# A change to a kernel

A Trainium2 kernel in raw Bass. Each change is traced through the code before it is run; then its result is given, and at the end why.

## The inputs

From the reference program:

~~~python
D_MODEL = 1024
BATCH = 1
SEQ = 512
DEPTH = 2
N_MIXERS = 2
N_RWKV_LAYERS = (DEPTH + N_MIXERS - 1) // N_MIXERS
N_DIFF_LAYERS = DEPTH // N_MIXERS
NORM_EPS = 1e-6
RW_HEAD = 64
RW_HEADS = D_MODEL // RW_HEAD
RW_WIDTH = RW_HEADS * RW_HEAD
RW_N_PROJ = 4
RW_N_MIX = 6
DECAY_LORA = max(32, int(round(1.8 * D_MODEL ** 0.5 / 32)) * 32)
ICLR_LORA = max(32, int(round(1.8 * D_MODEL ** 0.5 / 32)) * 32)
GN_EPS = 64e-5
DA_HEADS = 8
DA_QK_DIM = D_MODEL // DA_HEADS // 2
DA_V_DIM = 2 * DA_QK_DIM
DA_WIDTH = DA_HEADS * DA_V_DIM
DA_SUBLN_EPS = 1e-5
ROPE_THETA = 10000.0
Q_BLOCK = 128
PLE_DIM = 256
N_A_LAYERS = DEPTH // 2
N_B_LAYERS = DEPTH - N_A_LAYERS
CONV_WIDTH = 3
N_HEADS = 8
HEAD_DIM = 64
ATT_WIDTH = N_HEADS * HEAD_DIM
RMS_EPS = 1e-6
_drawn_inputs = setup_inputs
def setup_inputs(seed=0):
    out = dict(first_inputs(seed))
    for name, value in second_inputs(seed + 1).items():
        if name != "x":
            out[name + "_2"] = value
    return out
def setup_inputs(seed=0):
    import zlib
    import numpy as np
    out = dict(_drawn_inputs(seed))
    spreads = {}
    factors = {'rw_w1': 8.0,
     'rw_w2': 8.0,
     'rw_ln_b': 4.214,
     'da_lq1': 5.644,
     'da_lk1': 8.0,
     'da_lq2': 4.533,
     'da_lk2': 7.668,
     'pe_norm': 3.185,
     'norm_kv_2': 8.0,
     'norm_b_2': 7.831,
     'norm_f_2': 2.868}
    for name, (base, spread) in spreads.items():
        noise = np.random.default_rng([zlib.crc32(name.encode()), seed]).standard_normal(out[name].shape)
        drawn = base * np.exp(spread * noise) if base else spread * noise
        out[name] = __import__('jax').numpy.asarray(drawn.astype(out[name].dtype))
    for name, factor in factors.items():
        out[name] = (out[name] * factor).astype(out[name].dtype)
    return out
~~~

## The kernel

This version passes the check below. Parts that the changes do not touch are left out, as marked.

~~~python
import math
from contextlib import ExitStack
import numpy as np
import concourse.bass as bass
from concourse import mybir
P = 128
F32 = mybir.dt.float32
F32R = mybir.dt.float32r
ALU = mybir.AluOpType
ACT = mybir.ActivationFunctionType
AX = mybir.AxisListType
TOK = 512
DM = 1024
NT = DM // P
# ... lines 15 to 20 stand in the diff
SLOT = DM
NEG = -1.0e30
DECAY = math.exp(-0.5)
LAMBDA_INIT = 0.8 - 0.6 * math.exp(-0.3)
QK_SCALE = CH ** -0.5
NORM_EPS, GN_EPS, SUB_EPS = 1e-6, 64e-5, 1e-5
(G_RW, MU_R, MU_K, MU_V, MU_G, MU_W, MU_A, W0, A0, K_K, K_A, R_K, LN_W, LN_B, G_DA,
 G_PE0, G_PE1, G_FIRST, G_CONV, CONV0, CONV1, CONV2, G_KV, G_B, G_LAST, SUBLN) = range(26)
PARAM_ROWS = SUBLN * NT + 1
PRM_DMAS = 19
# ... lines 31 to 37 stand in the diff
CONST_W = _at
def constant_tables():
    q, k = np.meshgrid(np.arange(P), np.arange(P), indexing="ij")
    half = (q // CH) == (k // CH)
    s, t = np.arange(P)[:, None] % CH, np.arange(CH)[None, :]
    head_of = np.zeros((P, NT, HEADS))
    tile_of = np.zeros((P, NT, NT))
    for j in range(NT):
        tile_of[:, j, j] = 1.0
        for p in range(P):
# ... lines 48 to 54 stand in the diff
    head_rows = np.ascontiguousarray(head_of.transpose(2, 1, 0)).astype(np.float32)
    tile_rows = np.ascontiguousarray(tile_of.transpose(2, 1, 0)).astype(np.float32)
    freq = (1.0 / (10000.0 ** (np.arange(0, CH, 2, dtype=np.float32) / np.float32(CH)))).astype(np.float32)
    ang = (np.arange(TOK, dtype=np.float32)[:, None] * freq[None, :]).astype(np.float32)
    ang = np.concatenate([ang, ang], axis=1)
    sign = np.where(np.arange(CH) < CH // 2, -1.0, 1.0)
    cos = np.tile(np.cos(ang).T, (2, 1))
    sin = np.tile((np.sin(ang) * sign[None, :]).T, (2, 1))
    rope = np.stack([cos, sin], axis=1).astype(np.float32)
    keep = np.ones((P, TOK), np.float32)
    keep[:, ::CH] = 0.0
    return {"consts": consts, "head_rows": head_rows, "tile_rows": tile_rows,
            "rope_table": np.ascontiguousarray(rope), "keep": keep}
RUN_PLE = (0, 0)
RUN_K, RUN_R, RUN_V, RUN_GATE = (4, 16), (12, 24), (20, 32), (28, 40)
RUN_RWO, RUN_PE0 = (36, 48), (44, 56)
# ... lines 71 to 73 left out
RUN_CO, RUN_KV, RUN_QG, RUN_BO = (132, 144), (140, 152), (148, 160), (156, 168)
SLOTS, OUTS = 160, 176
# ... lines 76 to 80 left out
class Clock:
    def __init__(self, eng, sem):
        self.eng, self.sem, self.n, self.trip = eng, sem, 0, None
# ... lines 84 to 89 left out
    def step(self, ins):
        ins.then_inc(self.sem, 1)
        self.n += 1
        self.eng.wait_ge(self.sem, self.n if self.trip is None else self.trip * self.per + self.n)
def row(buf, j):
    return buf[:, j, :] if isinstance(j, int) else buf[:, bass.ds(j, 1), :]
def emit(nc, ctx, a, out):
    base = (nc.sbuf_base + 31) // 32 * 32
    at = [0]
    def place(name, shape, dtype, offset):
        size = int(np.prod(shape[1:])) * 4
        assert base + offset + size <= nc.sbuf_usable_end, (name, offset + size)
        return nc.alloc_sbuf_tensor_at("b_" + name, list(shape), dtype, offset=base + offset)
# ... lines 103 to 109 left out
    WRAW = resident("w_raw", [P, 4, NT, P])
    WHI = resident("w_hi", [P, 2, NT, P], F32R)
    WLO = resident("w_lo", [P, 2, NT, P], F32R)
    a_at = at[0]
# ... lines 114 to 121 left out
    def phase(entries, start=0):
        o, made = arena + start, []
        for name, shape in entries:
            made.append(place(name, shape, F32, o))
            o += (int(np.prod(shape[1:])) * 4 + 31) // 32 * 32
        return made
    H, DX, KT, RT, KH, NB, TMP, HEADROWS, KEEP, RK, PC = phase([
        ("h_t", [P, NT, TOK + 1]), ("dx", [P, NT, TOK]), ("k_tilde", [P, NT, TOK]), ("r_tilde", [P, NT, TOK]),
        ("k_hat", [P, NT, TOK]), ("n_b", [P, NT, TOK]), ("rw_tmp", [P, 4, TOK]), ("head_rows", [HEADS, NT, P]),
        ("keep_state", [P, TOK]), ("head_sums", [HEADS, TOK]),
        ("chunk_decay", [P, NC, NT])])
    h_size = NT * (TOK + 1) * 4
    kt_at, rt_at, kh_at, nb_at = (h_size + (1 + n) * FULL for n in range(4))
    LW1 = place("lora_w1", [P, 2, NT, LORA], F32, a_at + FULL + FULL // 2)
    LW2 = place("lora_w2", [LORA, 2, DM], F32, a_at + FULL // 2)
    (XROWS,) = phase([("x_rows", [P, TT, DM])], kh_at)
    PROWS, PRMROWS = phase([("p_rows", [P, 2, TT, PLE]), ("prm_rows", [P, 2, P])], nb_at)
    (PLEOUT,) = phase([("ple_out", [P, 4, TOK])], rt_at)
    (GT,) = phase([("gate_t", [P, NT, TOK])])
    (YT,) = phase([("y_t", [P, NT, TOK])], h_size)
    (PROB,) = phase([("problems", [P, CH, CH])], h_size)
    NBX, KTX, KHX, KRC, VTX, TTX, KS, VX, AKX, RC, WX, UX, STX = phase([
        ("nb_x", [P, 2, NT, P]), ("kt_x", [P, 2, NT, P]), ("kh_x", [P, 2, NT, P]), ("kr_c", [P, 2, NT, 2, CH]),
# ... lines 145 to 161 stand in the diff
        ("sq_t", [P, HT4, TOK]), ("sk_t", [P, HT4, TOK]), ("sv_rows", [P, TT, TOK]), ("sg_t", [P, HT4, TOK]),
        ("sv_stage", [P, 2, TOK]), ("sq_head", [P, 2, TOK]), ("sk_head", [P, 2, TOK]), ("sv_head", [P, 2, TT, P]),
        ("z_abs", [P, 2, 2, TOK]), ("softplus", [P, 2, 2, TOK]), ("suffix", [P, 2, 2, TOK]),
        ("weights", [P, 2, 2, TOK]), ("weights_t", [P, 2, 2, TOK])])
    FT, OROWS = phase([("final_t", [P, 2, TOK]), ("out_rows", [P, TT, DM])])
    PS = ctx.enter_context(nc.psum_tensor("banks", [P, 8, TOK], F32))
    BANK = [PS[:, n, :] for n in range(8)]
    made = {}
    def sem(name):
        if name not in made:
            made[name] = ctx.enter_context(nc.semaphore(name))
        return made[name]
# ... lines 174 to 177 left out
    D_KT, D_RT, D_KH, D_NB, D_VT = (dram("d_" + n, [NC, P, NT, CH]) for n in ("kt", "rt", "kh", "nb", "vt"))
    D_A, D_T = (dram("d_" + n, [NC, NT, 2, CH, CH]) for n in ("a", "t"))
    def cst(name):
        lo, hi = CONST_COLS[name]
        return CST[:, lo:hi]
    IDENT, ONES = cst("ident"), cst("ones")
# ... lines 184 to 195 left out
    def _(sp):
        def weights(tensor, g0, groups, col0=0, width=P, kt=NT):
            src = tensor.rearrange("(k p) n -> p k n", p=P)
            def four(trip):
                for u in range(4):
                    if g0 >= 4:
                        sp.wait_ge(sem("lo_done"), trip * 4 + (g0 + u - 3))
# ... lines 203 to 230 left out
        with sp.Fori(0, NC) as c:
            for src, dst in ((KT, D_KT), (RT, D_RT), (KH, D_KH), (NB, D_NB)):
                sp.dma_start(dst[bass.ds(c, 1)].rearrange("c p j t -> p (c j) t"),
                             src[:, :, bass.ds(c * CH, CH)]).then_inc(sem("spilled"), 16)
        weights(win, RUN_GATE[0], 2, 3 * DM)
        weights(a["rw_w_out"][0], RUN_RWO[0], 1)
        sp.wait_ge(sem("spilled"), 16 * 4 * NC)
        sp.wait_ge(sem("zeroed"), 5)
        with sp.Fori(0, NC // 2) as i:
            for b in range(2):
                c = i * 2 + b
                sp.wait_ge(sem("a_mm"), c + 1)
                sp.dma_start(KTC[:, b], D_KT[bass.ds(c, 1)].rearrange("c p j t -> p (c j) t")).then_inc(sem(f"a_in{b}"), 16)
                for h in range(2):
                    sp.dma_start(NBX[h * CH:(h + 1) * CH, b, :, h * CH:(h + 1) * CH],
                                 D_NB[bass.ds(c, 1), h * CH:(h + 1) * CH].rearrange("c p j t -> p (c j) t")
                                 ).then_inc(sem(f"a_in{b}"), 16)
        for b in range(2):
            sp.wait_ge(sem(f"a_out{b}"), 16 * NC + 32)
        sp.dma_start(PROB[:, :, :], D_A.rearrange("c j h s t -> (c j h) s t")).then_inc(sem("prob_in"), 16)
# ... lines 251 to 256 stand in the diff
                sp.wait_ge(sem("y_mm"), c + 1)
                got = sem(f"chunk_in{b}")
                for h in range(2):
                    hp = slice(h * CH, (h + 1) * CH)
# ... lines 261 to 268 stand in the diff
        sp.wait_ge(sem("y_done"), NC + 1)
        sp.wait_ge(sem("state_done"), 2 * NC + 2)
        sp.dma_start(BVT[:, :, :], D_BV.rearrange("j p t -> p j t")).then_inc(sem("gn_in"), 16)
        sp.dma_start(HEADROWS2[:, :, :], a["head_rows"]).then_inc(sem("gn_in"), 16)
        weights(a["rw_w_out"][0], RUN_RWO[0] + 4, 1, DM // 2)
        weights(a["pe_w_gate"][0], RUN_PE0[0], 1)
        sp.wait_ge(sem("act_ready"), A_RWO + NT)
        sp.dma_start(PP[:, :, :], D_PLE[0].rearrange("j p t -> p j t")).then_inc(sem("pp_in"), 16)
        sp.dma_start(ROPE[:, :, :], a["rope_table"]).then_inc(sem("da_in"), 16)
        sp.dma_start(TILEROWS[:, :, :], a["tile_rows"]).then_inc(sem("da_in"), 16)
        for n, name in enumerate(("da_lq1", "da_lk1", "da_lq2", "da_lk2")):
            sp.dma_start(LQ[:, n, :], a[name].to_broadcast([P, CH])).then_inc(sem("da_in"), 16)
# ... lines 281 to 287 left out
        with sp.Fori(0, NT // 2) as i:
            for b in range(2):
                j = i * 2 + b
                sp.wait_ge(sem("value_mm"), j * TT + TT)
                for dst, src in ((QS, DQT), (KSD, DKT)):
                    sp.dma_start(dst[:, b:b + 1, :], src[:, bass.ds(j, 1), :]).then_inc(sem(f"head_in{b}"), 16)
                sp.dma_start(VS[:, b], DV[:, :, bass.ds(j * P, P)]).then_inc(sem(f"head_in{b}"), 16)
# ... lines 295 to 308 left out
        sp.wait_ge(sem("bank_free"), RUN_QG[1] + HT4)
        sp.wait_ge(sem("sv_turned"), HT4 + 2)
        with sp.Fori(0, HT4 // 2) as i:
            for b in range(2):
                j = i * 2 + b
                sp.wait_ge(sem("pair_mm"), j * TT + TT)
                for dst, src in ((SQH, SQT), (SKH, SKT)):
                    sp.dma_start(dst[:, b:b + 1, :], src[:, bass.ds(j, 1), :]).then_inc(sem(f"pair_in{b}"), 16)
                sp.dma_start(SVH[:, b], SV[:, :, bass.ds(j * P, P)]).then_inc(sem(f"pair_in{b}"), 16)
        for t in range(TT):
            sp.wait_ge(sem("rows_out"), NT + 2)
            sp.dma_start(out[0, t * P:(t + 1) * P, :], OROWS[:, t, :]).then_inc(sem("stored"), 16)
# ... lines 321 to 331 stand in the diff
            hi, lo = block_at(WHI[:, g_slot]), block_at(WLO[:, g_slot])
            pe.matmul(dst, hi, ALO[:, k_act, :], start=first, stop=False)
            pe.matmul(dst, hi, AHI[:, k_act, :], start=False, stop=False)
            return pe.matmul(dst, lo, AHI[:, k_act, :], start=False, stop=last)
        def slot(run, trip, u, a0):
            g0, n0 = run
            pe.wait_ge(sem("lo_done"), trip * 4 + (g0 + u + 1))
            pe.wait_ge(sem("bank_free"), trip * 4 + (n0 + u - 3))
# ... lines 340 to 344 left out
        def dense(run, a0, groups=2, after=None):
            with pe.Fori(0, groups) as trip:
                for u in range(4):
                    slot(run, trip, u, a0)
# ... lines 349 to 352 left out
        def turn_four(dst, parts, rows=P):
            for n, part in enumerate(parts):
                last = pe.transpose(dst[:, n * P:(n + 1) * P], part, IDENT[0:rows, 0:rows])
            return last
# ... lines 357 to 363 left out
        pe.transpose(BANK[0][:, P:P + rest], PRMROWS[0:rest, 1, :], IDENT[0:rest, 0:rest]).then_inc(sem("prm_turned"), 1)
# ... lines 365 to 370 left out
        for j in range(NT):
# ... lines 372 to 375 left out
            turn_four(BANK[4 + j % 4], [XROWS[:, t, j * P:(j + 1) * P] for t in range(TT)]).then_inc(sem("x_turned"), 1)
        pe.wait_ge(sem("prm_done"), 1)
        for g in range(4):
            pe.wait_ge(sem("lo_done"), g + 1)
            for m in range(4):
                n = 4 * g + m
                if n >= 4:
                    pe.wait_ge(sem("bank_free"), n - 3)
# ... lines 384 to 418 left out
        for j in range(NT):
# ... lines 420 to 424 left out
            slot(RUN_R, j // 4, j % 4, A_R)
# ... lines 426 to 430 left out
        for j in range(NT):
            slot(RUN_V, j // 4, j % 4, A_V)
# ... lines 433 to 437 left out
        dense(RUN_GATE, A_GATE)
        with pe.Fori(0, NC // 2) as i:
            for b in range(2):
                c = i * 2 + b
                pe.wait_ge(sem(f"a_in{b}"), i * 48 + 48)
                pe.wait_ge(sem("a_masked"), c + 1)
                for j in range(NT):
# ... lines 445 to 456 stand in the diff
                    m = pe.matmul(BANK[j // 4][:, (j % 4) * P:(j % 4 + 1) * P], KHX[:, b, j, :],
                                  KRC[:, b, j].rearrange("p n t -> p (n t)"), start=True, stop=True)
                    if j % 4 == 3:
                        m.then_inc(sem("kr_mm"), 1)
                for j in range(NT):
                    m = pe.matmul(BANK[2][:, j * CH:(j + 1) * CH], NBX[:, b, j, :], KRC[:, b, j, 1, :], start=True, stop=True)
# ... lines 463 to 465 left out
                for n, src in enumerate((KHX, NBX)):
                    for g in range(2):
                        turn_four(BANK[4 + 2 * n + g], [src[:, b, 4 * g + m, :] for m in range(4)]
                                  ).then_inc(sem("rows_mm"), 1)
                pe.wait_ge(sem("y_done"), c + 1)
                turn_four(BANK[3], [VTX[:, b, m, :] for m in range(4)]).then_inc(sem("rows_mm"), 1)
                pe.wait_ge(sem("kr_masked"), c * 5 + 2)
                turn_four(BANK[0], [VTX[:, b, 4 + m, :] for m in range(4)]).then_inc(sem("rows_mm"), 1)
# ... lines 474 to 504 left out
        pe.wait_ge(sem("y_done"), NC + 1)
        pe.wait_ge(sem("state_done"), NC * 2 + 2)
# ... lines 507 to 528 left out
        def turn_v(trip, u):
            pe.wait_ge(sem("bank_free"), trip * 4 + (RUN_DV[1] + u + 1))
# ... lines 531 to 534 left out
        dense(RUN_DV, A_DA, after=turn_v)
        dense(RUN_DG, A_DA)
        pe.wait_ge(sem("v_turned"), NT + 2)
        pe.wait_ge(sem("bank_free"), RUN_DG[1] + NT)
# ... lines 539 to 581 left out
        for j in range(NT):
            if j >= 2:
                pe.wait_ge(sem("sub_scaled"), j - 1)
            pe.matmul(BANK[5 + j % 2], TILEROWS[:, j, :], RK8[:, :], start=True, stop=True).then_inc(sem("sub_bcast"), 1)
# ... lines 586 to 593 left out
        def turn_sv(trip, u):
            pe.wait_ge(sem("bank_free"), RUN_KV[1] + HT4 + u + 1)
            pe.wait_ge(sem("sv_turned"), u + 1)
            turn_four(BANK[4 + u % 2], [SVST[:, u % 2, t * P:(t + 1) * P] for t in range(TT)]).then_inc(sem("sv_mm"), 1)
# ... lines 598 to 607 left out
        pe.wait_ge(sem("bank_free"), RUN_QG[1] + NT)
        pair_steps = [(b, q) for b in range(2) for q in range(TT)]
        NS = len(pair_steps)
        with pe.Fori(0, HT4 // 2) as i:
            def logits(s):
# ... lines 613 to 617 left out
                for h in range(2):
                    hp = slice(h * CH, (h + 1) * CH)
# ... lines 620 to 629 left out
            def values(s):
# ... lines 631 to 633 left out
                for h in range(2):
                    pe.wait_ge(sem("weights_turned"), i * 2 * NS + (2 * s + h + 3))
                    hp = slice(h * CH, (h + 1) * CH)
# ... lines 637 to 649 left out
        g0, n0 = RUN_BO
        for u in range(4):
            pe.wait_ge(sem("lo_done"), g0 + u + 1)
            for m2 in range(2):
                n = n0 + 2 * u + m2
                pe.wait_ge(sem("bank_free"), n - 3)
# ... lines 656 to 665 left out
        for j in range(NT):
            pe.wait_ge(sem("final_scaled"), j + 1)
            pe.wait_ge(sem("rows_out"), j + 1)
            turn_four(BANK[4 + j % 2], [FT[:, j % 2, t * P:(t + 1) * P] for t in range(TT)]).then_inc(sem("final_mm"), 1)
    @block.scalar
    def _(act):
        def hi(g, trip=0):
# ... lines 673 to 675 left out
            act.activation(WHI[:, g % 2], WRAW[:, g % 4], ACT.Copy).then_inc(sem("hi_done"), 1)
# ... lines 677 to 684 left out
        def split_plain(src, a0, ready, r0, tiles=NT, before=0):
            if before:
                act.wait_ge(sem("mm_done"), before)
            for k in range(tiles):
                act.wait_ge(ready, r0 + k + 1)
                act.activation(AHI[:, k, :], src(k), ACT.Copy).then_inc(sem("hi_act"), 1)
# ... lines 691 to 718 left out
        for t in range(4):
            act.wait_ge(sem("p_turned"), t + 1)
            act.activation(AHI[:, t, :], BANK[4 + t], ACT.Copy).then_inc(sem("hi_act"), 1)
        for j in range(NT):
            square(0, j, j)
        for g in range(4):
# ... lines 725 to 727 left out
            for n in range(4 * g, 4 * g + 4):
                act.wait_ge(sem("bank_free"), n + 1)
# ... lines 730 to 732 left out
        act.activation(TMP[0:LORA, 1, :], BANK[6][0:LORA, :], ACT.Copy).then_inc(sem("lora_act"), 1)
# ... lines 734 to 743 left out
        for j in range(NT):
            hi(RUN_K[0] + j + 2)
            act.wait_ge(sem("bank_free"), RUN_K[1] + j + 1)
            act.activation(KT[:, j, :], KH[:, j, :], ACT.Square, scale=prm(K_K, j)).then_inc(sem("kk_squared"), 1)
        act.wait_ge(sem("kk_sum"), 1)
        act.activation(RK[:, :], BANK[4][0:HEADS, :], ACT.Sqrt).then_inc(sem("kk_sqrt"), 1)
# ... lines 750 to 763 left out
        split_plain(mixed, A_GATE, sem("mix_done"), 3 * NT, before=RUN_GATE[1])
        act.wait_ge(sem("bank_free"), RUN_GATE[1])
        def gate_body(trip, u):
            act.wait_ge(sem("mm_done"), trip * 4 + (RUN_GATE[1] + u + 1))
            act.activation(row(GT, trip * 4 + u), BANK[u], ACT.Silu).then_inc(sem("bank_free"), 1)
        run(RUN_GATE, gate_body)
        with act.Fori(0, NC // 2) as i:
            for b in range(2):
                c = i * 2 + b
                act.wait_ge(sem("a_masked"), c + 3)
# ... lines 774 to 779 stand in the diff
                for n in range(4):
                    act.wait_ge(sem("rows_mm"), c * 6 + (n + 1))
                    g = n % 2
                    act.activation(KS[:, n // 2, 4 * g:4 * g + 4, :], BANK[4 + n], ACT.Copy).then_inc(sem("rows_kept"), 1)
                for g in range(2):
                    act.wait_ge(sem("rows_mm"), c * 6 + (5 + g))
                    act.activation(VX[:, 4 * g:4 * g + 4, :], BANK[3 - 3 * g], ACT.Copy).then_inc(sem("v_kept"), 1)
                for g in range(2):
                    act.wait_ge(sem("w_mm"), c * 2 + (g + 1))
                    act.activation(WX[:, 4 * g:4 * g + 4, :], BANK[1 + g], ACT.Copy).then_inc(sem("w_kept"), 1)
                for g in range(2):
                    act.wait_ge(sem("u_mm"), c * 2 + (g + 1))
                    act.activation(UX[:, 4 * g:4 * g + 4, :], BANK[4 + g], ACT.Copy).then_inc(sem("u_kept"), 1)
        for j in range(NT):
            act.wait_ge(sem("gn_center"), j + 1)
            act.activation(YT[:, j, :], BANK[4 + j % 2], ACT.Copy).then_inc(sem("gn_kept"), 1)
# ... lines 796 to 807 left out
        def embed(v, n):
            def body(trip, u):
                act.wait_ge(sem("bank_free"), trip * 4 + (n + u + 1))
# ... lines 811 to 817 left out
        act.activation(STAT[:, 2, 2:4], STAT[:, 2, 0:2], ACT.Exp).then_inc(sem("lambda_exp"), 1)
# ... lines 819 to 831 left out
        def d_gate(trip, u):
            act.wait_ge(sem("bank_free"), trip * 4 + (RUN_DG[1] + u + 1))
            j = trip * 4 + u
            act.activation(row(DGT, j), row(DGT, j), ACT.Silu).then_inc(sem("dg_done"), 1)
        run(RUN_DG, d_gate)
        with act.Fori(0, NT // 2) as i:
            def exps(s):
                w = (s % TT + 1) * P
                act.wait_ge(sem("neg_max"), i * 8 + (s + 1))
                for comp in range(2):
                    act.activation(ES[:, s % 2, comp, 0:w], PS[:, 2 * (s % 2) + comp, 0:w], ACT.Exp,
                                   bias=STAT[:, s % 2, 2 + comp:3 + comp], scale=QK_SCALE,
                                   accum_out=STAT[:, s % 2, 4 + comp:5 + comp]).then_inc(sem("exp_done"), 1)
            def keep_att(s):
# ... lines 846 to 848 left out
                act.activation(ATTT[:, s % 2, 0:w], BANK[4 + s % 2][:, 0:w], ACT.Copy).then_inc(sem("att_turned"), 1)
# ... lines 850 to 856 left out
        for j in range(NT):
# ... lines 858 to 860 left out
            act.activation(SQ[:, j % 2, :], DQT[:, j, :], ACT.Square).then_inc(sem("sub_squared"), 1)
        act.wait_ge(sem("sub_mm"), NT)
        act.activation(RK8[:, :], BANK[4][0:NT, :], ACT.Sqrt, bias=eps(2)[0:NT], scale=1.0 / P).then_inc(sem("sub_sqrt"), 1)
        split_plain(lambda k: DQT[:, k, :], A_DAO, sem("sub_done"), 0)
# ... lines 865 to 874 left out
        def c_gate(trip, u):
            act.wait_ge(sem("bank_free"), trip * 4 + (RUN_CG[1] + u + 1))
# ... lines 877 to 892 left out
        for u in range(NT):
            hi(RUN_QG[0] + u + 2)
            if u >= HT4:
                act.wait_ge(sem("bank_free"), RUN_QG[1] + u + 1)
                act.activation(SGT[:, u - HT4, :], SGT[:, u - HT4, :], ACT.Silu).then_inc(sem("sg_done"), 1)
        NS = 2 * TT
        own = Clock(act, sem("act_chain"))
# ... lines 900 to 933 left out
    def _(dve):
# ... lines 935 to 940 left out
        own = Clock(dve, sem("dve_chain"))
        tt, ts, stt = dve.tensor_tensor, dve.tensor_scalar, dve.scalar_tensor_tensor
        def got(n, trip=0):
            dve.wait_ge(sem("mm_done"), trip * 4 + (n + 1))
        def lo_plain(src, a0, tiles=NT):
            for k in range(tiles):
                dve.wait_ge(sem("hi_act"), a0 + k + 1)
                tt(ALO[:, k, :], src(k), AHI[:, k, :].bitcast(F32), ALU.subtract).then_inc(sem("act_ready"), 1)
        def lo_scaled(g, a0):
            for k in range(NT):
                dve.wait_ge(sem("hi_act"), a0 + k + 1)
                stt(out=ALO[:, k, :], in0=XT[:, k, :], scalar=prm(g, k), in1=AHI[:, k, :].bitcast(F32),
                    op0=ALU.mult, op1=ALU.subtract).then_inc(sem("act_ready"), 1)
        def accumulate(v, j, u):
# ... lines 955 to 958 left out
            else:
                dve.wait_ge(sem("acc_done"), j + NT * v)
                tt(ACC[:, :], ACC[:, :], sq, ALU.add).then_inc(sem("acc_done"), 1)
# ... lines 962 to 964 left out
        def mix(mu, a0, m0):
            def one(k):
                if k >= 2:
                    dve.wait_ge(sem("act_ready"), a0 + k - 1)
                stt(out=SQ[:, k % 2, :], in0=DX[:, k, :], scalar=prm(mu, k), in1=H[:, k, 1:TOK + 1],
                    op0=ALU.mult, op1=ALU.add).then_inc(sem("mix_done"), 1)
            one(0)
            for k in range(NT):
# ... lines 973 to 975 left out
                tt(ALO[:, k, :], SQ[:, k % 2, :], AHI[:, k, :].bitcast(F32), ALU.subtract).then_inc(sem("act_ready"), 1)
# ... lines 977 to 979 left out
        for t in range(4):
            dve.wait_ge(sem("hi_act"), t + 1)
            tt(ALO[:, t, :], BANK[4 + t], AHI[:, t, :].bitcast(F32), ALU.subtract).then_inc(sem("act_ready"), 1)
# ... lines 983 to 988 left out
        def embed_out(n):
# ... lines 990 to 992 left out
            dve.tensor_copy(PLEOUT[:, n % 4, :], BANK[n % 4]).then_inc(sem("bank_free"), 1)
# ... lines 994 to 997 left out
        for j in range(NT):
# ... lines 999 to 1001 left out
            for mu, dst in ((MU_W, KT), (MU_A, KH)):
                stt(out=dst[:, j, :], in0=DX[:, j, :], scalar=prm(mu, j), in1=H[:, j, 1:TOK + 1],
                    op0=ALU.mult, op1=ALU.add).then_inc(sem("lora_mix"), 1)
# ... lines 1005 to 1013 left out
        for j in range(NT):
            got(RUN_K[1] + j)
            dve.tensor_copy(KH[:, j, :], BANK[j % 4]).then_inc(sem("bank_free"), 1)
# ... lines 1017 to 1024 left out
        for j in range(NT):
# ... lines 1026 to 1040 left out
            dve.sem_inc(sem("bank_free"), 1)
# ... lines 1042 to 1046 left out
        dve.tensor_copy(RK[:, :], BANK[7][0:HEADS, :]).then_inc(sem("bonus_kept"), 1)
        mix(MU_V, A_V, 2 * NT)
        for j in range(NT):
            got(RUN_V[1] + j)
            if j >= 2:
                dve.wait_ge(sem(f"v_out{j % 2}"), 32 * (j // 2))
            dve.tensor_copy(TMP[:, j % 2, :], BANK[j % 4]).then_inc(sem("bank_free"), 1)
            dve.wait_ge(sem("bonus_bcast"), j + 1)
            dve.wait_ge(sem("bank_free"), RUN_V[1] + j + 1)
            tt(TMP[:, 2 + j % 2, :], TMP[:, j % 2, :], BANK[5 + j % 2], ALU.mult).then_inc(sem("bonus_v"), 1)
        mix(MU_G, A_GATE, 3 * NT)
        dve.wait_ge(sem("spilled"), 16 * 4 * NC)
        for b in range(2):
            dve.wait_ge(sem(f"v_out{b}"), 128)
        for t in (NBX, KTX, KHX, VTX, TTX):
            dve.memset(t[:, :, :, :], 0.0).then_inc(sem("zeroed"), 1)
        strict_s = cst("strict_s").unsqueeze(1).to_broadcast([P, NT, CH])
        with dve.Fori(0, NC // 2) as i:
            for b in range(2):
                c = i * 2 + b
                dve.wait_ge(sem("a_mm"), c + 3)
                dve.wait_ge(sem(f"a_out{b}"), i * 32 + 32)
# ... lines 1069 to 1083 stand in the diff
            for b in range(2):
                c = i * 2 + b
                for g in range(2):
                    dve.wait_ge(sem("kr_mm"), c * 3 + (g + 1))
                    kr = BANK[g].rearrange("p (j n t) -> p j n t", n=2, t=CH)
                    for h in range(2):
                        m = tt(AKX[:, 4 * g:4 * g + 4, h * CH:(h + 1) * CH], kr[:, :, 0, :],
                               strict_x[:, h:h + 1, :].to_broadcast([P, 4, CH]), ALU.mult)
                    m.then_inc(sem("kr_masked"), 1)
                    tt(RC[:, 4 * g:4 * g + 4, 0, :], kr[:, :, 1, :], incl.unsqueeze(1).to_broadcast([P, 4, CH]), ALU.mult
                       ).then_inc(sem("kr_masked"), 1)
                dve.wait_ge(sem("kr_mm"), c * 3 + 3)
                tt(RC[:, :, 1, :], BANK[2].rearrange("p (j t) -> p j t", t=CH),
                   incl.unsqueeze(1).to_broadcast([P, NT, CH]), ALU.mult).then_inc(sem("kr_masked"), 1)
                for g in range(2):
                    st = STX[:, 4 * g:4 * g + 4, :]
                    dve.wait_ge(sem("s_mm"), c * 2 + (g + 1))
                    tt(st, st, BANK[6 + g].rearrange("p (j t) -> p j t", t=P), ALU.add).then_inc(sem("state_sum"), 1)
                    dve.wait_ge(sem("state_sum"), c * 2 + (g + 1))
                    decay = PC[:, bass.ds(c, 1), 4 * g:4 * g + 4].rearrange("p c j -> p (c j)").unsqueeze(2)
                    tt(st, st, decay.to_broadcast([P, 4, P]), ALU.mult).then_inc(sem("state_done"), 1)
# ... lines 1105 to 1120 left out
        def residual(run, v):
            with dve.Fori(0, 2) as trip:
                for u in range(4):
                    j = trip * 4 + u
                    got(run[1] + u, trip)
                    tt(row(XT, j), row(XT, j), BANK[u], ALU.add).then_inc(sem("xt_done"), 1)
                    dve.wait_ge(sem("xt_done"), j + (NT * v + 1))
                    dve.sem_inc(sem("bank_free"), 1)
                    sum_tile(v, trip, u)
        def sum_tile(v, trip, u):
# ... lines 1131 to 1133 left out
            tt(ACC[:, :], ACC[:, :], SQ[:, u % 2, :], ALU.add).then_inc(sem("acc_done"), 1)
# ... lines 1135 to 1140 left out
        def embed(run, v, load):
            clear_acc()
            dve.wait_ge(sem("pp_in"), 16 * load)
            with dve.Fori(0, 2) as trip:
                own.enter(trip, 4)
                for u in range(4):
# ... lines 1147 to 1149 left out
                    tt(t, BANK[u], RB[:, :], ALU.mult).then_inc(sem("bank_free"), 1)
                    dve.wait_ge(sem("ple_gate"), trip * 4 + (NT * (load - 1) + u + 1))
                    own.step(tt(t, t, row(PP, j), ALU.mult))
                    tt(row(XT, j), row(XT, j), t, ALU.add).then_inc(sem("xt_done"), 1)
# ... lines 1154 to 1158 left out
        for n in range(2):
            own.step(tt(LQ[:, 2 * n, :], LQ[:, 2 * n, :], LQ[:, 2 * n + 1, :], ALU.mult))
            dve.tensor_reduce(LAM[:, n:n + 1], LQ[:, 2 * n, :], AX.X, ALU.add).then_inc(sem("lambda_sums"), 1)
# ... lines 1162 to 1169 left out
        for r, dst, k0 in ((RUN_DQ, DQT, 0), (RUN_DK, DKT, NT)):
            with dve.Fori(0, 2) as trip:
                own.enter(trip, 4)
                for u in range(4):
                    dve.wait_ge(sem("rotated"), trip * 4 + (k0 + u + 1))
                    tt(RTMP[:, 1, :], BANK[u], ROPE[:, 0, :], ALU.mult).then_inc(sem("bank_free"), 1)
                    own.step(tt(RTMP[:, 2, :], RTMP[:, 0, :], ROPE[:, 1, :], ALU.mult))
                    tt(row(dst, trip * 4 + u), RTMP[:, 1, :], RTMP[:, 2, :], ALU.add).then_inc(sem("rope_done"), 1)
                own.leave(2)
        with dve.Fori(0, 2) as trip:
            for u in range(4):
                got(RUN_DV[1] + u, trip)
                dve.wait_ge(sem("v_turned"), trip * 4 + (u + 1))
                tt(VSTAGE[:, u % 2, :], BANK[u], RB[:, :], ALU.mult).then_inc(sem("bank_free"), 1)
        with dve.Fori(0, 2) as trip:
            for u in range(4):
                got(RUN_DG[1] + u, trip)
                tt(row(DGT, trip * 4 + u), BANK[u], RB[:, :], ALU.mult).then_inc(sem("bank_free"), 1)
        mask = cst("causal_add").unsqueeze(1).to_broadcast([P, 2, P])
        with dve.Fori(0, NT // 2) as i:
            own.enter(i, 8 * 5)
            def maxima(s):
# ... lines 1192 to 1197 left out
                ts(STAT[:, par, 2:4], STAT[:, par, 0:2], -QK_SCALE, None, ALU.mult).then_inc(sem("neg_max"), 1)
            def combine(s):
# ... lines 1200 to 1205 left out
                stt(out=ATT[:, par, 0:w], in0=ES[:, par, 0, 0:w], scalar=STAT[:, par, 8:9], in1=ES[:, par, 1, 0:w],
                    op0=ALU.mult, op1=ALU.add).then_inc(sem("att_done"), 1)
            maxima(0)
            for s in range(8):
# ... lines 1210 to 1212 left out
                if s == 5:
                    dve.wait_ge(sem("value_mm"), i * 8 + (2 * TT + TT))
                    dve.tensor_copy(row(DQT, i * 2), BANK[6]).then_inc(sem("head_out"), 1)
            dve.wait_ge(sem("value_mm"), i * 8 + (2 * TT + 2 * TT))
            dve.tensor_copy(row(DQT, i * 2 + 1), BANK[7]).then_inc(sem("head_out"), 1)
            own.leave(NT // 2)
        dve.wait_ge(sem("sub_sqrt"), 1)
        dve.reciprocal(RK8[:, :], RK8[:, :]).then_inc(sem("sub_rstd"), 1)
# ... lines 1221 to 1245 left out
        with dve.Fori(0, 2) as trip:
            for u in range(4):
                got(RUN_CC[1] + u, trip)
                tt(CU[:, bass.ds(trip * 4 + u, 1), 2:TOK + 2], BANK[u], RB[:, :], ALU.mult).then_inc(sem("bank_free"), 1)
        dve.wait_ge(sem("bank_free"), RUN_CX[1])
        with dve.Fori(0, 2) as trip:
            own.enter(trip, 4 * 3)
            for u in range(4):
# ... lines 1254 to 1258 left out
                tt(x, BANK[u], RB[:, :], ALU.mult).then_inc(sem("bank_free"), 1)
                dve.wait_ge(sem("bank_free"), trip * 4 + (RUN_CX[1] + u + 1))
# ... lines 1261 to 1263 left out
                stt(out=y, in0=tap(0), scalar=prm(CONV0, j), in1=y, op0=ALU.mult, op1=ALU.add).then_inc(sem("taps_done"), 1)
            own.leave(2)
        dve.wait_ge(sem("taps_done"), NT)
        with dve.Fori(0, 2) as trip:
            for u in range(4):
                got(RUN_CB[1] + u, trip)
                x, y = CTMP[:, u % 2, :], row(CV, trip * 4 + u)
                tt(x, BANK[u], RB[:, :], ALU.mult).then_inc(sem("bank_free"), 1)
                dve.wait_ge(sem("bank_free"), trip * 4 + (RUN_CB[1] + u + 1))
                tt(y, y, x, ALU.mult).then_inc(sem("b_done"), 1)
        dve.wait_ge(sem("b_done"), NT)
        with dve.Fori(0, 2) as trip:
            for u in range(4):
                got(RUN_CG[1] + u, trip)
                x, y = CTMP[:, 2 + u % 2, :], row(CV, trip * 4 + u)
                tt(x, BANK[u], RB[:, :], ALU.mult).then_inc(sem("bank_free"), 1)
# ... lines 1280 to 1286 left out
        for u in range(HT4):
            got(RUN_KV[1] + u)
            tt(SKT[:, u, :], BANK[u], RB[:, :], ALU.mult).then_inc(sem("bank_free"), 1)
        for u in range(HT4):
            got(RUN_KV[1] + HT4 + u)
            dve.wait_ge(sem("sv_turned"), u + 1)
            tt(SVST[:, u % 2, :], BANK[u], RB[:, :], ALU.mult).then_inc(sem("bank_free"), 1)
        lo_scaled(G_B, A_QG)
        for u in range(HT4):
            got(RUN_QG[1] + u)
            stt(out=SQT[:, u, :], in0=BANK[u], scalar=QK_SCALE, in1=RB[:, :], op0=ALU.mult, op1=ALU.mult
                ).then_inc(sem("bank_free"), 1)
        for u in range(HT4):
            got(RUN_QG[1] + HT4 + u)
            tt(SGT[:, u, :], BANK[u], RB[:, :], ALU.mult).then_inc(sem("bank_free"), 1)
        dve.wait_ge(sem("sg_done"), HT4)
        NS = 2 * TT
        strict_mul = cst("strict_mul").unsqueeze(1).to_broadcast([P, 2, P])
# ... lines 1305 to 1347 left out
            dve.sem_inc(sem("bank_free"), 1)
# ... lines 1349 to 1371 left out
~~~

## The check

Each version is built for the chip and then run in the instruction-level simulator with its race detector on. The run must end, and the outputs must be finite and agree with the reference within bounds. A version can fail by a data race, a semaphore race, a deadlock, NaN or inf, wrong values, a read of memory that it has not written, or a refusal by the build. The simulator fills memory that was never written with NaN and refuses most reads of bytes that still belong to an earlier tile. The race detector takes semaphore waits and drains, with what follows from them, as order. Queue order serves between TensorE's matmuls and transposes, except in the row-tile case below; on another engine it does not order a compute instruction's write after an earlier compute instruction's read, whatever the distance. It also counts as data races, when nothing orders them, two engines on one PSUM bank and 32-partition quadrant, reads included; two matmuls from different row tiles of one tiling mode into one bank and quadrant; and two Pool instructions in which different Q7 cores both read or both write the same 16 partitions, the cores being counted from each operand's start partition. A wait on an engine's compute instruction covers its earlier compute instructions. Most reads of SBUF or PSUM bytes last written under another tensor's name are refused, padding included.

## Change 1, to the kernel above

~~~diff
--- before.py
+++ after.py
@@ -15,6 +15,7 @@
 TT = TOK // P
 CH = 64
 NC = TOK // CH
+BL = CH // 2
 HEADS = DM // CH
 LORA = 64
 PLE = 256
@@ -31,7 +32,7 @@
 CONST_COLS = {}
 _at = 0
 for _name, _w in (("ident", P), ("ones", P), ("center", P), ("causal_add", P), ("strict_add", P),
-                  ("strict_mul", P), ("strict_x", P), ("strict_s", CH), ("incl_s", CH), ("head_of", NT * HEADS),
+                  ("strict_mul", P), ("strict_x", P), ("strict_s", CH), ("diagonal", P), ("between", P), ("incl_s", CH), ("head_of", NT * HEADS),
                   ("tile_of", NT * NT), ("eps", 4)):
     CONST_COLS[_name] = (_at, _at + _w)
     _at += _w
@@ -48,7 +49,8 @@
             head_of[p, j, 2 * j + p // CH] = 1.0
     eps = np.tile(np.array([NORM_EPS, GN_EPS, SUB_EPS, 1.0]), (P, 1))
     parts = [np.eye(P), np.ones((P, P)), np.eye(P) - half / CH, np.where(k <= q, 0.0, NEG),
-             np.where(k < q, 0.0, NEG), (k < q) * 1.0, ((k % CH) > (q % CH)) * half * 1.0, (t > s) * 1.0, (t >= s) * 1.0,
+             np.where(k < q, 0.0, NEG), (k < q) * 1.0, ((k % CH) > (q % CH)) * half * 1.0, (t > s) * 1.0,
+             ((k // BL) == (q // BL)) * 1.0, half * ((k // BL) == (q // BL) + 1) * 1.0, (t >= s) * 1.0,
              head_of.reshape(P, -1), tile_of.reshape(P, -1), eps]
     consts = np.concatenate(parts, axis=1).astype(np.float32)
     assert consts.shape == (P, CONST_W)
@@ -145,17 +147,20 @@
         ("vt_x", [P, 2, NT, P]), ("tt_x", [P, 2, NT, P]), ("k_rows", [P, 2, NT, P]), ("v_rows", [P, NT, P]),
         ("ak_x", [P, NT, P]), ("r_c", [P, NT, 2, CH]), ("w_x", [P, NT, P]), ("u_x", [P, NT, P]),
         ("state_x", [P, NT, P])], kt_at)
-    KTC, NA, OUTER = phase([("kt_c", [P, 2, NT, CH]), ("a_nb", [P, 2, NT, CH]), ("outer", [P, (CH // 2) ** 2])],
+    BDIAG, BETW = (WX[:, :, :], UX[:, :, :]), (KS[:, 0], KS[:, 1])
+    BDIAGT, BPROD = (KHX[:, 0], KHX[:, 1]), (NBX[:, 0], NBX[:, 1])
+    KTC, NA, OUTER = phase([("kt_c", [P, 2, NT, CH]), ("a_nb", [P, 2, NT, CH]), ("outer", [P, 2, (CH // 4) ** 2])],
                            kt_at + 17 * 4096)
+    TALL = place("t_all", [P, NC, NT, P], F32, a_at)
     BVT, HEADROWS2, RK2, YTMP = phase([("bonus_v", [P, NT, TOK]), ("head_rows2", [HEADS, NT, P]),
                                        ("gn_rstd", [HEADS, TOK]), ("gn_tmp", [P, 2, TOK])], kt_at)
     PP, PTMP = phase([("ple_in", [P, NT, TOK]), ("ple_tmp", [P, 2, TOK])])
-    (DQT, DKT, DV, DGT, ROPE, RTMP, VSTAGE, QS, KSD, VS, ES, ATT, ATTT, STAT, TILEROWS, RK8, LQ) = phase([
+    (DQT, DKT, DV, DGT, ROPE, RTMP, VSTAGE, QS, KSD, VS, ES, ATT, ATTT, STAT, TILEROWS, RK8) = phase([
         ("dq_t", [P, NT, TOK]), ("dk_t", [P, NT, TOK]), ("dv_rows", [P, TT, DM]), ("dg_t", [P, NT, TOK]),
         ("rope", [P, 2, TOK]), ("rope_tmp", [P, 3, TOK]), ("v_stage", [P, 2, TOK]), ("q_head", [P, 2, TOK]),
         ("k_head", [P, 2, TOK]), ("v_head", [P, 2, TT, P]), ("exps", [P, 2, 2, TOK]), ("att", [P, 2, TOK]),
-        ("att_t", [P, 2, TOK]), ("stats", [P, 3, 16]), ("tile_rows", [NT, NT, P]), ("head_rstd8", [NT, TOK]),
-        ("lambda_rows", [P, 4, CH])])
+        ("att_t", [P, 2, TOK]), ("stats", [P, 3, 16]), ("tile_rows", [NT, NT, P]), ("head_rstd8", [NT, TOK])])
+    LQ = RTMP[:, 2, 0:4 * CH].rearrange("p (n d) -> p n d", d=CH)
     CU, CV, CTMP = phase([("conv_u", [P, NT, TOK + 2]), ("conv_v", [P, NT, TOK]), ("conv_tmp", [P, 4, TOK])])
     HT4 = NT // 2
     (SQT, SKT, SV, SGT, SVST, SQH, SKH, SVH, SAB, SSP, SSUF, SATT, SATTT) = phase([
@@ -251,6 +256,15 @@
         sp.wait_ge(sem("inverse_done"), 1)
         sp.dma_start(D_T.rearrange("c j h s t -> (c j h) s t"), PROB[:, :, :]).then_inc(sem("t_out"), 16)
         sp.wait_ge(sem("t_out"), 16)
+        for c in range(NC):
+            if c >= 2:
+                sp.wait_ge(sem("diagonal_done"), c - 1)
+                sp.wait_ge(sem("between_done"), c - 1)
+            for h in range(2):
+                hp = slice(h * CH, (h + 1) * CH)
+                sp.dma_start(TTX[hp, c % 2, :, hp], D_T[c, :, h].rearrange("j s t -> s j t")
+                             ).then_inc(sem(f"blocks_in{c % 2}"), 16)
+        sp.wait_ge(sem("t_kept"), NC)
         with sp.Fori(0, NC // 2) as i:
             for b in range(2):
                 c = i * 2 + b
@@ -261,8 +275,7 @@
                     for dst, src in ((NBX, D_NB), (KTX, D_KT), (KHX, D_KH), (VTX, D_VT)):
                         sp.dma_start(dst[hp, b, :, hp], src[bass.ds(c, 1), hp].rearrange("c p j t -> p (c j) t")
                                      ).then_inc(got, 16)
-                    sp.dma_start(TTX[hp, b, :, hp],
-                                 D_T[bass.ds(c, 1), :, h].rearrange("c j s t -> s (c j) t")).then_inc(got, 16)
+                sp.dma_start(TTX[:, b], TALL[:, bass.ds(c, 1)].rearrange("p c j t -> p (c j) t")).then_inc(got, 16)
                 for n, src in enumerate((D_KT, D_RT)):
                     sp.dma_start(KRC[:, b, :, n, :], src[bass.ds(c, 1)].rearrange("c p j t -> p (c j) t")
                                  ).then_inc(got, 16)
@@ -321,11 +334,28 @@
         sp.wait_ge(sem("stored"), 16 * TT)
     @block.gpsimd
     def _(pool):
-        with pool.Fori(0, SLOTS // 4) as i:
-            for u in range(4):
-                pool.wait_ge(sem("hi_done"), i * 4 + (u + 1))
-                pool.tensor_tensor(WLO[:, u % 2], WRAW[:, u], WHI[:, u % 2].bitcast(F32), ALU.subtract
-                                   ).then_inc(sem("lo_done"), 1)
+        def low_part(slot, u):
+            pool.wait_ge(sem("hi_done"), slot + (u + 1))
+            pool.tensor_tensor(WLO[:, u % 2], WRAW[:, u], WHI[:, u % 2].bitcast(F32), ALU.subtract
+                               ).then_inc(sem("lo_done"), 1)
+        def low_parts(g0, groups):
+            with pool.Fori(0, groups) as i:
+                for u in range(4):
+                    low_part(i * 4 + g0, u)
+        low_parts(0, RUN_RWO[0] // 4)
+        for u in range(2):
+            low_part(RUN_RWO[0], u)
+        between_mask = cst("between").unsqueeze(1).to_broadcast([P, NT, P])
+        for c in range(NC):
+            pool.wait_ge(sem(f"blocks_in{c % 2}"), 32 * (c // 2 + 1))
+            if c >= 2:
+                pool.wait_ge(sem("dm_mm"), c - 1)
+            if c == 0:
+                pool.wait_ge(sem("inverse_done"), 1)
+            pool.tensor_tensor(BETW[c % 2], TTX[:, c % 2], between_mask, ALU.mult).then_inc(sem("between_done"), 1)
+        for u in range(2, 4):
+            low_part(RUN_RWO[0], u)
+        low_parts(RUN_RWO[0] + 4, (SLOTS - RUN_RWO[0]) // 4 - 1)
     @block.tensor
     def _(pe):
         def split_product(dst, g_slot, block_at, k_act, first, last):
@@ -445,12 +475,40 @@
                     last = pe.matmul(BANK[4 + b][:, j * CH:(j + 1) * CH], NBX[:, b, j, :], KTC[:, b, j, :],
                                      start=True, stop=True)
                 last.then_inc(sem("a_mm"), 1)
+        pe.wait_ge(sem("bank_free"), RUN_GATE[1] + NT)
+        def turn_diagonal(c):
+            pe.wait_ge(sem("diagonal_done"), c + 1)
+            if c:
+                pe.wait_ge(sem("dturn_kept"), c)
+            for g in range(2):
+                m = turn_four(BANK[g], [BDIAG[c % 2][:, 4 * g + m4, :] for m4 in range(4)])
+            m.then_inc(sem("dturn_mm"), 1)
+        def block_product(banks, lhs, rhs, done):
+            for j in range(NT):
+                m = pe.matmul(BANK[banks + j // 4][:, (j % 4) * P:(j % 4 + 1) * P], lhs[:, j, :], rhs[:, j, :],
+                              start=True, stop=True)
+            m.then_inc(done, 1)
+        turn_diagonal(0)
+        for c in range(NC + 1):
+            if c + 1 < NC:
+                turn_diagonal(c + 1)
+            if c < NC:
+                pe.wait_ge(sem("between_done"), c + 1)
+                pe.wait_ge(sem("dturn_kept"), c + 1)
+                if c:
+                    pe.wait_ge(sem("dm_kept"), c)
+                block_product(2, BETW[c % 2], BDIAGT[c % 2], sem("dm_mm"))
+            if c:
+                pe.wait_ge(sem("dm_kept"), c)
+                if c >= 2:
+                    pe.wait_ge(sem("t_kept"), c - 1)
+                block_product(4, BPROD[(c - 1) % 2], BDIAG[(c - 1) % 2], sem("t_mm"))
         pe.wait_ge(sem("state_zero"), 1)
-        pe.wait_ge(sem("bank_free"), RUN_GATE[1] + NT)
+        pe.wait_ge(sem("t_kept"), NC)
         with pe.Fori(0, NC // 2) as i:
             for b in range(2):
                 c = i * 2 + b
-                pe.wait_ge(sem(f"chunk_in{b}"), i * 192 + 192)
+                pe.wait_ge(sem(f"chunk_in{b}"), i * 176 + 176)
                 pe.wait_ge(sem("v_kept"), c * 2 + 2)
                 pe.wait_ge(sem("w_kept"), c * 2 + 2)
                 for j in range(NT):
@@ -774,6 +832,17 @@
                 for h in range(2):
                     act.dma_start(D_A[bass.ds(c, 1), :, h].rearrange("c j s t -> s (c j) t"),
                                   NA[h * CH:(h + 1) * CH, b]).then_inc(sem(f"a_out{b}"), 16)
+        for c in range(NC + 1):
+            if c < NC:
+                act.wait_ge(sem("dturn_mm"), c + 1)
+                if c >= 2:
+                    act.wait_ge(sem("dm_mm"), c - 1)
+                act.activation(BDIAGT[c % 2], PS[:, 0:2, :].rearrange("p g (j t) -> p (g j) t", t=P), ACT.Copy
+                               ).then_inc(sem("dturn_kept"), 1)
+            if c:
+                act.wait_ge(sem("t_mm"), c)
+                act.activation(TALL[:, c - 1], PS[:, 4:6, :].rearrange("p g (j t) -> p (g j) t", t=P), ACT.Copy
+                               ).then_inc(sem("t_kept"), 1)
         with act.Fori(0, NC // 2) as i:
             for b in range(2):
                 c = i * 2 + b
@@ -1069,15 +1138,34 @@
                 tt(NA[:, b], BANK[4 + b].rearrange("p (j t) -> p j t", t=CH), strict_s, ALU.mult
                    ).then_inc(sem("a_masked"), 1)
         dve.wait_ge(sem("prob_in"), 16)
-        for s in range(1, CH - 1):
-            n = CH - 1 - s
-            outer = OUTER[:, 0:s * n].rearrange("p (j t) -> p j t", t=n)
-            own.step(tt(outer, PROB[:, 0:s, s:s + 1].to_broadcast([P, s, n]),
-                        PROB[:, s:s + 1, s + 1:CH].to_broadcast([P, s, n]), ALU.mult))
-            own.step(tt(PROB[:, 0:s, s + 1:CH], PROB[:, 0:s, s + 1:CH], outer, ALU.add))
+        blocks = PROB[:, :, :].rearrange("p (b s) (c t) -> p b c s t", b=2, c=2)
+        for s in range(1, BL - 1):
+            n = BL - 1 - s
+            outer = OUTER[:, :, 0:s * n].rearrange("p b (j t) -> p b j t", t=n)
+            products = [tt(outer[:, b], blocks[:, b, b, 0:s, s:s + 1].to_broadcast([P, s, n]),
+                           blocks[:, b, b, s:s + 1, s + 1:BL].to_broadcast([P, s, n]), ALU.mult) for b in range(2)]
+            own.step(products[-1])
+            sums = [tt(blocks[:, b, b, 0:s, s + 1:BL], blocks[:, b, b, 0:s, s + 1:BL], outer[:, b], ALU.add)
+                    for b in range(2)]
+            own.step(sums[-1])
         diagonal = PROB[:, :, :].rearrange("p s t -> p (s t)")[:, 0:CH * CH:CH + 1]
         dve.memset(diagonal, 1.0).then_inc(sem("inverse_done"), 1)
         dve.memset(STX[:, :, :], 0.0).then_inc(sem("state_zero"), 1)
+        diagonal_mask = cst("diagonal").unsqueeze(1).to_broadcast([P, NT, P])
+        def diagonal_blocks(c):
+            dve.wait_ge(sem(f"blocks_in{c % 2}"), 32 * (c // 2 + 1))
+            if c >= 2:
+                dve.wait_ge(sem("t_mm"), c - 1)
+            tt(BDIAG[c % 2], TTX[:, c % 2], diagonal_mask, ALU.mult).then_inc(sem("diagonal_done"), 1)
+        diagonal_blocks(0)
+        for c in range(NC):
+            if c + 1 < NC:
+                diagonal_blocks(c + 1)
+            dve.wait_ge(sem("dm_mm"), c + 1)
+            if c >= 2:
+                dve.wait_ge(sem("t_mm"), c - 1)
+            tt(BPROD[c % 2], PS[:, 2:4, :].rearrange("p g (j t) -> p (g j) t", t=P),
+               IDENT.unsqueeze(1).to_broadcast([P, NT, P]), ALU.add).then_inc(sem("dm_kept"), 1)
         strict_x = cst("strict_x").rearrange("p (h t) -> p h t", t=CH)
         incl = cst("incl_s")
         with dve.Fori(0, NC // 2) as i:
~~~

### Trace

1. The hunks in order.
 - `BL = CH // 2` = 32.
 - Two [P, P] masks, `diagonal` and `between`, join the constant table, and `parts` gains the two arrays.
 - Aliases: `BDIAG` on `WX`/`UX`, `BETW` on `KS`, `BDIAGT` on `KHX`, `BPROD` on `NBX`. `OUTER` shrinks, `TALL` is placed at `a_at`, and `LQ` moves into `RTMP[:, 2]`.
 - SP: sixteen block loads into `TTX` (`blocks_in0/1`), a wait on `t_kept`, and chunk loads of `TTX` now from `TALL`.
 - Pool: its loop is cut in three, with eight `between` products in the middle.
 - PE: `turn_diagonal` (banks 0, 1), block products (banks 2, 3 and banks 4, 5), and a chunk count of 176.
 - ACT: copies banks 0-1 to `BDIAGT` and banks 4-5 to `TALL`.
 - DVE: elimination on two 32-wide blocks, then `diagonal_blocks` and `BPROD`.

2. Constants. The names run `strict_x, strict_s, diagonal, between, incl_s`, and the arrays run strict_x, `(t > s)`, diagonal, between, `(t >= s)`. The widths are P and P, so columns and names agree. With q as the partition, `between` selects k-block = q-block + 1 inside one head, which is the upper off-diagonal block. This closes.

3. Space. `CST` grows 1024 bytes. Without `LQ` the attention phase shrinks from 115904 to 114880 bytes, which leaves the `h_t` phase the largest at 114976. The net growth is 96 bytes if these set the maximum. The resident lines are left out, so the total cannot be formed and nothing is charged here.

4. The aliases. In units of 4096 from `kt_at`: `NBX` 0-2, `KHX` 4-6, `TTX` 10-12, `KS` 12-14, `WX` 17-18, `UX` 18-19, `STX` 19-20. `KTC` lies on `WX`, `NA` on `UX` and `OUTER` on `STX`.
 - Can `BDIAG` overwrite `NA` while ACT's DMA still reads it? SP waits `a_out` for both b before `prob_in`, and DVE waits `prob_in`. This closes.
 - Do the zeros between heads in `KHX` and `NBX` survive for the recurrence? `BDIAGT` is the transpose of a block-diagonal matrix. `BPROD` is a head-block-diagonal product plus the identity. The cross-head entries stay 0, so this closes.

5. `TALL` holds 8·8·128·4 = 32768 bytes from `a_at`, where the names and `LW1`/`LW2` offsets suggest the split activations sit; the declaring lines are left out. The last gate matmuls are covered by `pe.wait_ge(sem("bank_free"), RUN_GATE[1] + NT)` before any new product, so ACT's first write of `TALL` would follow them.

6. `LQ` in `RTMP[:, 2, 0:256]`. The DMA runs after `act_ready` reaches `A_RWO + NT`, past the recurrence. DVE writes `RTMP[:, 2, :]` in the rope loop, after `lambda_sums`. The waits through `lambda_exp` are on omitted lines 1162 to 1169, so that write-after-read is not decided from print.

7. Pool counts. `low_parts(0, 9)` covers slots 0-35, the two single calls cover 36 and 37, then 38 and 39, and `low_parts(40, 30)` covers 40-159, making 160 in all. Slot 37 needs `hi_done` 38. The two-ahead calls elsewhere, such as `hi(RUN_K[0] + j + 2)`, fit that being given during the gate run, though `run` itself is left out. Operands are SBUF only, which is legal for Pool.

8. Elimination. s runs 1..30 with n = 31 − s, and the largest product is 15·16 = 240 ≤ 256. For b = 0 and 1, rows 0..s−1 of the block take column s times row s, as the old code did over 64. Both products are complete at `own.step(products[-1])` and both sums at the second step, because a wait covers earlier instructions of that engine. Block (0, 1) is left raw for `between`. With D = diagonal blocks and M = off block, the wanted inverse is D + D·M·D. The first product uses `BETW` as stationary, giving Mᵀ·Dᵀ. Adding the identity and multiplying as a stationary against D gives (I + D·M)·D. The mathematics is right.

9. Chunk counts. Per chunk the four-source loads number 8, plus one `TTX` load and two `KRC` loads: 11·16 = 176, matching `i * 176 + 176`. The old count was 12·16 = 192. This closes.

10. SP block loads. For c = 0 and 1 there is no wait. For c = 2 SP needs `diagonal_done` 1 and `between_done` 1, which release `TTX[:, 0]`. Each c gives 32 on its own parity semaphore, so the consumers' `32 * (c // 2 + 1)` is exact, and a later increment is gated on both consumers.

11. The pipeline, first trips. DVE runs `diagonal_blocks(0)` with no `t_mm` wait, so `diagonal_done` = 1. PE's `turn_diagonal(0)` passes, and ACT copies it: `dturn_kept` = 1.
 - DVE c = 0: `diagonal_blocks(1)` gives `diagonal_done` = 2, then it waits `dm_mm` 1.
 - PE c = 0: `turn_diagonal(1)` needs `diagonal_done` 2 and `dturn_kept` 1, and passes. The product into banks 2 and 3 needs `between_done` 1, which Pool gives, and `dm_mm` = 1. `if c:` is false, so no `t_mm` increment is made.
 - DVE then writes `BPROD[0]`: `dm_kept` = 1.

12. Second trip. Does the look-ahead fit two `BDIAG` buffers?
 - DVE c = 1 begins with `diagonal_blocks(2)`. It waits `blocks_in0` ≥ 64, which SP supplies, then `dve.wait_ge(sem("t_mm"), c - 1)` with c = 2, that is `t_mm` ≥ 1. The wait protects `BDIAG[0]`, still needed as `rhs` of the final product of chunk 0.
 - PE c = 1 begins with `turn_diagonal(c + 1)` = `turn_diagonal(2)`, which waits `pe.wait_ge(sem("diagonal_done"), c + 1)` = 3.
 - `diagonal_done` is 2, and its third increment is the product in DVE's `diagonal_blocks(2)`, behind `t_mm` ≥ 1.
 - `t_mm` is incremented only by `block_product(4, BPROD[(c - 1) % 2], BDIAG[(c - 1) % 2], sem("t_mm"))`, first at PE c = 1 but below `turn_diagonal(2)`.
 PE's own instruction stream stops at its wait, so that product is never issued. PE waits on DVE, and DVE waits on PE.

13. Can another engine break the circle? ACT at c = 1 needs `dturn_mm` 2, already given by `turn_diagonal(1)`, and copies `BDIAGT[1]`. It then waits `t_mm` 1 for `TALL[:, 0]`. Pool reaches c = 2 and does `between` after `dm_mm` 1, then stops at c = 3 on `dm_mm` 2. SP stops at c = 4 on `diagonal_done` 3. None increments `t_mm` or `diagonal_done`. The circle stands on every schedule.

14. Could a race come earlier? Up to the stop, ACT's reads of banks 0 and 1 are bracketed by `dturn_mm` and `dturn_kept`, and DVE's read of banks 2 and 3 follows `dm_mm` 1, with the next write there behind `dm_kept`. `NBX`, `KHX` and `KS` are last used before `prob_in` or `spilled`. Nothing is unordered.

15. Weighing. The certain fault is the cycle of step 12: PE turns chunk 2 before it finishes chunk 0, while DVE may not refill `BDIAG[0]` until chunk 0 is finished. The unseen lambda wait and the space margin are only possibilities and rank below it. The forecast is a deadlock, with PE at `diagonal_done` ≥ 3 and DVE at `t_mm` ≥ 1.

Verdict before the run: it deadlocks (chance of passing: 3 in 100).

### Result

The version deadlocked.

~~~text
DeadlockException: Deadlock detected!
simulate(): machine quiescent with 9 timeline(s) still parked — deadlock:
  Core 0: DVE waits for PE, PE waits for DVE.
  The program has branches, so an instruction said to be still to come may never run.
  Core 0: DVE is stuck at I-8090 (TensorTensor, kernel.py:1159): t_mm (Sem176) is 0 and must be >= 1. PE I-2441 (Matmult, kernel.py:488) would add 1, but comes 25 instructions after I-2413, where PE is stuck; 7 more instructions would add to it.
  Core 0: PE is stuck at I-2413 (EventSemaphore, just before kernel.py:385): diagonal_done (Sem123) is 2 and must be >= 3. DVE I-8090 (TensorTensor, kernel.py:1159) would add 1, but DVE is stuck at it; 5 more instructions would add to it.
  Core 0: SP is stuck at I-456 (EventSemaphore, just before kernel.py:265): diagonal_done (Sem123) is 2 and must be >= 3. DVE I-8090 (TensorTensor, kernel.py:1159) would add 1, but DVE is stuck at it; 5 more instructions would add to it.
  Core 0: ACT is stuck at I-5815 (Activation, kernel.py:844): t_mm (Sem176) is 0 and must be >= 1. PE I-2441 (Matmult, kernel.py:488) would add 1, but comes 25 instructions after I-2413, where PE is stuck; 7 more instructions would add to it.
  Core 0: PL is stuck at I-1195 (TensorTensor, kernel.py:355): dm_mm (Sem148) is 1 and must be >= 2. PE I-2432 (Matmult, kernel.py:488) would add 1, but c
~~~

## Trying a fix

Step 12 found this cycle: DVE I-8090 needs `t_mm` ≥ 1 and has 0, while PE at I-2413 needs `diagonal_done` ≥ 3 and has 2. PE must issue chunk c - 1's last product before `turn_diagonal(c + 1)`, which keeps the guard on `BDIAG`. The message is cut in the Pool line.

~~~diff
--- before.py
+++ after.py
@@ -491,6 +491,4 @@
         turn_diagonal(0)
         for c in range(NC + 1):
-            if c + 1 < NC:
-                turn_diagonal(c + 1)
             if c < NC:
                 pe.wait_ge(sem("between_done"), c + 1)
@@ -504,4 +502,6 @@
                     pe.wait_ge(sem("t_kept"), c - 1)
                 block_product(4, BPROD[(c - 1) % 2], BDIAG[(c - 1) % 2], sem("t_mm"))
+            if c + 1 < NC:
+                turn_diagonal(c + 1)
         pe.wait_ge(sem("state_zero"), 1)
         pe.wait_ge(sem("t_kept"), NC)
~~~

Trip c now gives `dm_mm` c + 1, then `t_mm` c, and only then waits `diagonal_done` c + 2. DVE's refill needs just that `t_mm` c, and the `dm_kept` c before it came from DVE's previous trip. ACT needs `dturn_mm` c + 1 from PE's previous trip. Counts, banks and space are unchanged. The remaining risk is a fault hidden behind the stop, chiefly the left-out waits around `LQ` in `RTMP`; those waits are likely present. Chance of passing: 87 in 100.

The patched version passed the check.

The patched version passed; it was not run on a chip. The run confirms that the moved turn cures the cycle with every guard kept. It gives up one look-ahead: the turn of chunk c + 1 no longer precedes chunk c's first product, though it still precedes chunk c's last one. Moving only the last product above the turn would be another place to mend (not run). The forecast's "needs just that `t_mm` c" is false: `diagonal_blocks(c + 1)` also waits on `blocks_in`. The `LQ` remark guessed at left-out lines.

## Why change 1 failed

An engine stopped at a semaphore wait does not issue its own later increment, so a use of its own that frees a buffer must stand above its wait for that buffer's refill. Before the change these lines had no such exchange: DVE alone did the inversion, between `prob_in` and `inverse_done`. The Trainium skill's guide to debugging hangs names an unsatisfiable set of semaphore waits as a cause, so a chip would hang too (not run).

The trace in hindsight. Step 12 decided it and holds. Step 13 also matches the message for ACT, Pool and SP. Steps 3, 5, 6 and 7 rested partly on left-out lines. The result settles the space doubt of step 3, since the kernel was built and simulated. The pass of the patched version settles for the check the `TALL` and `LQ` overlaps and Pool's slot order; it does not settle them for a chip.

To carry over. When a look-ahead stage is added over two buffers, run the third item by hand: check that the engine waiting for the refill has already issued any use of its own that the refill waits for.
